# A change to a kernel

A Trainium2 kernel in raw Bass. Each change is traced through the code before it is run; then its result is given, and at the end why.

## The inputs

From the reference program:

~~~python
D_MODEL = 1024
BATCH = 1
SEQ = 512
DEPTH = 1
DEC_BATCH = 8
DEC_SEQ = 4
PAST_LEN = 4096
PAGE_SIZE = 128
D_RNN = D_MODEL
N_LRU_BLOCKS = 16
LRU_BLOCK = D_RNN // N_LRU_BLOCKS
LRU_CONV_W = 4
LRU_C = 8.0
D_CONV = D_MODEL
CONF_CONV_W = 31
N_EXPERTS = 16
N_GROUPS = 4
EXPERTS_PER_GROUP = N_EXPERTS // N_GROUPS
TOP_K = 2
D_EXPERT = D_MODEL // 2
N_IN = 2 * D_RNN + 2 * D_CONV + 2 * D_MODEL
SPLITS = [D_RNN, 2 * D_RNN, 2 * D_RNN + D_CONV, 2 * D_RNN + 2 * D_CONV, 2 * D_RNN + 2 * D_CONV + D_MODEL]
RMS_EPS = 1e-6
LN_EPS = 1e-5
kernel_name = 'hawk_conformer_moe_adaln_step'
~~~

The reference program's inputs, by name, type and shape:

~~~text
x_prompt: float32 [1, 512, 1024]
x_sample: float32 [8, 4, 1024]
state_lru_h: float32 [1, 8, 1024]
state_lru_conv: float32 [1, 8, 3, 1024]
state_conf_conv: float32 [1, 8, 30, 1024]
c_prompt: float32 [1, 1024]
c_sample: float32 [8, 1024]
w_ada: float32 [1, 1024, 6144]
b_ada: float32 [1, 6144]
g_mix: float32 [1, 1024]
g_ffn: float32 [1, 1024]
w_in: float32 [1, 1024, 6144]
b_in: float32 [1, 6144]
lru_conv_w: float32 [1, 4, 1024]
lru_conv_b: float32 [1, 1024]
lru_wa: float32 [1, 16, 64, 64]
lru_ba: float32 [1, 1024]
lru_wx: float32 [1, 16, 64, 64]
lru_bx: float32 [1, 1024]
lru_lambda: float32 [1, 1024]
w_lru_o: float32 [1, 1024, 1024]
conf_conv_w: float32 [1, 31, 1024]
conf_conv_b: float32 [1, 1024]
conf_ln_g: float32 [1, 1024]
conf_ln_b: float32 [1, 1024]
w_conf_o: float32 [1, 1024, 1024]
w_out: float32 [1, 1024, 1024]
w_router: float32 [1024, 16]
b_router: float32 [16]
w_gate: float32 [1, 16, 1024, 512]
w_up: float32 [1, 16, 1024, 512]
w_down: float32 [1, 16, 512, 1024]
g_final: float32 [1024]
~~~

## The kernel

This version passes the check below. Parts that the changes do not touch are left out, as marked.

~~~python
from contextlib import ExitStack
import concourse.bass as bass
from concourse import mybir
F32 = mybir.dt.float32
F32R = mybir.dt.float32r
BF16 = mybir.dt.bfloat16
I32 = mybir.dt.int32
ALU = mybir.AluOpType
ACT = mybir.ActivationFunctionType
AX = mybir.AxisListType.X
P = 128
D = 1024
# ... lines 13 to 21 left out
GC = 4
GW = GC * P
# ... lines 24 to 41 left out
G_U, G_GATE, G_CA, G_CB, G_BL, G_BC = 0, 2, 4, 6, 8, 10
def weight_stream():
    s = [("in", g) for g in (G_CA, G_CB, G_CA + 1, G_CB + 1, G_U, G_U + 1, G_GATE, G_GATE + 1)]
    s += [("in", G_BC), ("co", 0), ("in", G_BC + 1), ("co", 1)]
    s += [("in", G_BL), ("lo", 0), ("in", G_BL + 1), ("lo", 1)]
    return [(kind, g, c) for kind, g in s for c in range(2)]
def build(nc, a):
    stream = weight_stream()
    split_no, split_at = {}, []
    for n, (kind, g, c) in enumerate(stream):
        split_no[n] = len(split_at)
        split_at.append(n)
    HW = GW // 2
    PIECE = KC * HW
    with ExitStack() as ctx:
# ... lines 57 to 92 left out
        def carve(region, at, dims):
# ... lines 94 to 96 left out
            v = region[:, at:at + n]
# ... lines 98 to 104 left out
        ada_w = [[carve(x, at, (KC, 2 * P)) for x, at in two_of] for two_of in
# ... lines 106 to 126 left out
        tt = carve(region_b, 4352 + 2 * GC * T, (2, T))
        ii = carve(region_b, 4352 + 3 * GC * T - 2 * T, (2, T))
# ... lines 129 to 134 left out
        xc = carve(region_d, 4352, (GC, T))
        rec = carve(region_d, 6528, (2, T))
        xc_flat = [region_d[:, 4352 + 2 * h * T:4352 + 2 * (h + 1) * T] for h in range(2)]
        ii_flat, rec_flat = region_b[:, 4352 + 3 * GC * T - 2 * T:4352 + 3 * GC * T], region_d[:, 6528:6528 + 2 * T]
# ... lines 139 to 150 left out
        bg = [carve(region_e, m * T, (T,)) for m in range(GC - 1)] + [carve(region_d, 7616, (T,))]
# ... lines 152 to 185 left out
        hst = sb("hst", [P, 2, GC * NS])
# ... lines 187 to 198 left out
        mod_scr = nc.dram_tensor("mod_scr", (NSEQ, 6 * D), F32, kind="Internal").ap()
        hf_scr = nc.dram_tensor("hf_scr", (T, D), F32, kind="Internal").ap()
        acc_scr = nc.dram_tensor("acc_scr", (T + CAP, D), F32, kind="Internal").ap()
# ... lines 202 to 234 left out
        w_lo_ok = sem("w_lo_ok")
# ... lines 236 to 296 left out
        z_ok = sem("z_ok")
        last_tr = sem("last_tr")
# ... lines 299 to 348 left out
        ov_pe = sem("ov_pe")
        ov_dve = sem("ov_dve")
        ov_act = sem("ov_act")
        ov_st = sem("ov_st")
        ov_done = sem("ov_done")
        hot_ok = sem("hot_ok")
        row_lo_ok = sem("row_lo_ok")
        sum_ps = sem("sum_ps")
        fin_dve = sem("fin_dve")
        fin_act = sem("fin_act")
        gain_ok = sem("gain_ok")
        fin_rstd = sem("fin_rstd")
        fin_ok = sem("fin_ok")
        outs_done = sem("outs_done")
        last_out = sem("last_out")
        hrow_out = sem("hrow_out")
        y_out = [sem(f"y_out{s}") for s in range(2)]
        def cols(w, g):
            return w[0].rearrange("(k p) n -> p k n", p=P)[:, :, g * GW:(g + 1) * GW]
        source = {"in": a["w_in"], "co": a["w_conf_o"], "lo": a["w_lru_o"]}
        piece_of = {key_n: n for n, key_n in enumerate(stream)}
        x_p, x_s = a["x_prompt"][0], a["x_sample"].rearrange("s t d -> (s t) d")
        def x_rows(t):
            return x_s if t == NT - 1 else x_p[t * P:(t + 1) * P, :]
        work = []
        for g in (G_CA, G_CB, G_CA + 1, G_CB + 1, G_U, G_U + 1, G_GATE, G_GATE + 1):
            work += [("in", g, m) for m in range(GC)]
            if g == G_GATE + 1:
                work += [("mean", 0, 0)]
        for h, w in ((0, "co"), (1, "co"), (0, "lo"), (1, "lo")):
            g = (G_BC if w == "co" else G_BL) + h
            for m in range(GC):
                work += [("in", g, m)]
# ... lines 382 to 392 stand in the diff
        ada_after = {3 + c: c for c in range(2 * KC)}
        ada_done = 4 * KC
        units = []
        for e in range(NE + 1):
            if e < NE:
                units += [(w, e, c) for w in ("gate", "up") for c in range(2)]
            if e:
                units += [("down", e - 1, c) for c in range(2)]
        unit_no = {x: n for n, x in enumerate(units)}
        def hi_slot(n):
            return slot[n % SLOTS][:, 0, :]
        def lo_slot(n):
            return slot[n % SLOTS][:, 1, :]
        def raw_slot(n):
            return unit_raw[(n + 2) % RAWS]
        def last_use(n):
            kind, g, c = stream[n]
# ... lines 410 to 416 stand in the diff
            return ps[:, bank(n):bank(n) + 2, 0:HALF]
        def drained(eng, n):
            if n < 0:
                return
            if by_act[n]:
                eng.wait_ge(pair_act, sum(by_act[:n + 1]))
            else:
                eng.wait_ge(pair_dve, n + 1 - sum(by_act[:n + 1]))
        def two(v):
            return v.rearrange("p (h t) -> p h t", h=2)
        def seqs(v):
            return v.rearrange("p (s t) -> p s t", s=NS)
        def sum_banks(t):
            first = (2, 5, 0)[t % 3]
            return [first, first + 1], ps[0:TILES[t], first:first + 2, :]
        def x_bank(t):
            return (0, 2, 4, 0, 2)[t]
        class Chain:
            def __init__(self, eng, s):
                self.eng, self.s, self.n = eng, s, 0
            def do(self, ins):
                ins.then_inc(self.s, 1)
                self.n += 1
                return ins
            def wait(self):
                self.eng.wait_ge(self.s, self.n)
            def wait_but_one(self):
                self.eng.wait_ge(self.s, self.n - 1)
            def link(self, ins):
                self.do(ins)
                self.wait()
        LAST_DMAS = (1 + NS) + (1 + NS)
        block = ctx.enter_context(nc.Block())
        @block.sync
        def _(sp):
            def load(n):
                kind, g, c = stream[n]
                if n >= 2:
                    sp.wait_ge(w_lo_ok, n - 1)
                sp.dma_start(raw[n % 2], source[kind][0].rearrange("(k p) n -> p k n", p=P)
# ... lines 457 to 474 left out
            load_ada(0)
            load_ada(1)
            load_ada(2)
            load(1)
            sp.wait_ge(ada_k, KC)
            sp.wait_ge(x_tr, 2)
            load_ada(3)
            load(2)
            sp.wait_ge(zeroed, 5)
            for r in (1, 2):
                load_bias(r)
            sp.wait_ge(ada_k, 3 * KC)
            sp.dma_start(glu_s, a["conv_states"].rearrange("p (k s t) -> p k s t", k=KC, s=NS)).then_inc(states_in, 16)
            load(3)
            for c in range(2):
                load_ada_more(c)
            for w, src in zip(gate_w, (a["lru_wa"], a["lru_wx"])):
                for b in range(2):
                    sp.dma_start(w[64 * b:64 * b + 64, :, 64 * b:64 * b + 64],
                                 src[0].rearrange("(c b) i j -> b i c j", b=2)[b]).then_inc(bd_in, 16)
            sp.dma_start(wr[:, :, :], a["w_router"].rearrange("(p k) n -> p k n", p=P)).then_inc(bd_in, 16)
            sp.dma_start(br[:, :], a["b_router"].rearrange("(o n) -> o n", o=1).to_broadcast([P, NE]))\
              .then_inc(bd_in, 16)
            for i in range(1, KC):
                if i >= 2:
                    load(2 + i)
                sp.dma_start(acc_scr[(i - 1) * 96:i * 96, :], zero_row[0:96, :]).then_inc(y_clear, 16)
                load_ada_more(2 * i)
                load_ada_more(2 * i + 1)
            sp.dma_start(a["ccs"][0, :, 0:W30 - TS, :], a["state_conf_conv"][0, :, TS:W30, :])\
              .then_inc(outs_done, 16)
            def store_mod(r):
                sp.wait_ge(ada_ok, r)
# ... lines 508 to 514 stand in the diff
                    store_mod(1)
                if n == 13:
                    store_mod(2)
            sp.wait_ge(last_sb, 1)
            sp.dma_start(a["ccp"][0, 0], last_glu[0:W30, :]).then_inc(last_out, 16)
            for s in range(NS):
                sp.dma_start(a["ccs"][0, s, W30 - TS:, :], last_glu[W30 + TS * s:W30 + TS * (s + 1), :])\
                  .then_inc(last_out, 16)
            sp.wait_ge(last_sb, 2)
            sp.dma_start(a["lcp"][0, 0], last_u[0:W3, :]).then_inc(last_out, 16)
            for s in range(NS):
                r = W3 + TS * (s + 1)
                sp.dma_start(a["lcs"][0, s], last_u[r - W3:r, :]).then_inc(last_out, 16)
            for n in range(rows_at, len(stream)):
                load(n)
            sp.wait_ge(mod_store, 16 * 8)
            def spread(dst, j, done):
                src = mod_scr[:, j * D:(j + 1) * D]
                sp.dma_start(dst[:, 0, :], src[0:1, :].to_broadcast([P, D])).then_inc(done, 16)
                sp.dma_start(dst[0:TSAMP, 1, :], src[1:NSEQ, :].unsqueeze(1).to_broadcast([NS, TS, D]))\
                  .then_inc(done, 16)
            sp.wait_ge(last_out, 16 * LAST_DMAS)
            sp.wait_ge(z_ok, 4)
            spread(sh2_bc, 3, bc_in)
            sp.wait_ge(z_lo_ok, 2)
            sp.dma_start(wo[0], cols(a["w_out"], 0)).then_inc(wo_full[0], 16)
            sp.wait_ge(w_lo_ok, len(split_at))
            sp.dma_start(wo[1], cols(a["w_out"], 1)).then_inc(wo_full[1], 16)
            sp.wait_ge(pairs, place[("in", G_BL + 1, GC - 1)] + 1)
            spread(gt1_bc, 2, bc_in)
            spread(g2_bc, 4, bc_in)
            sp.wait_ge(last_sb, 3)
            sp.dma_start(a["hp"][0], last_h[0:1, :]).then_inc(hrow_out, 16)
            sp.dma_start(a["hs"][0], last_h[TS:TS * NS + 1:TS, :]).then_inc(hrow_out, 16)
            sp.wait_ge(pairs, len(work))
# ... lines 550 to 603 left out
        def _(pool):
            g = nc.gpsimd
            ch = Chain(pool, pool_step)
            ch.do(g.memset(ident[:, :], 0.0))
            ch.do(g.memset(tri[:, :], 0.0))
            ch.wait()
# ... lines 610 to 641 left out
            def gate_glu(k):
                n = place[("in", G_CB + k // GC, k % GC)]
                pool.wait_ge(pair_act, sum(by_act[:n + 1]))
                g.tensor_tensor(glu[:, k, W30:], glu[:, k, W30:], sg[:, k % 2, :], ALU.mult).then_inc(conv_ok, 1)
            def split_lo(q):
                pool.wait_ge(w_hi_ok, q + 1)
                g.tensor_tensor(w_lo[:, q % 2], raw[split_at[q] % 2], w_hi[:, q % 2].bitcast(F32), ALU.subtract)\
                 .then_inc(w_lo_ok, 1)
# ... lines 650 to 676 left out
            gate_glu(1)
            split_lo(4)
            gate_glu(2)
            split_lo(5)
            gate_glu(3)
            products(1)
            split_lo(6)
            products(2)
            split_lo(7)
            gate_glu(4)
            split_lo(8)
            gate_glu(5)
            products(3)
            gate_glu(6)
            split_lo(9)
            gate_glu(7)
            pool.wait_ge(y_clear, 16 * (KC - 1))
            g.memset(u[:, :, 0:W3], 0.0).then_inc(us_ok, 1)
            products(4)
            for k in range(1, 4):
                add_block(k)
            split_lo(10)
            split_lo(11)
            products(5)
            add_block(4)
            split_lo(12)
            split_lo(13)
            products(6)
            add_block(5)
            split_lo(14)
            split_lo(15)
            products(7)
            add_block(6)
            split_lo(16)
# ... lines 711 to 718 stand in the diff
                pool.wait_ge(hf_dve, t + 1)
                if t == 0:
                    pool.wait_ge(bc_in, 16 * 6)
                if t < NT - 1:
                    hk = hf[0:n, t % 2, :].rearrange("p (k q) -> p k q", k=KC)
                    g.tensor_tensor(hk, hk, sh2_bc[0:n, t // 4, :].rearrange("p (q k) -> p k q", k=KC), ALU.add)\
                     .then_inc(hf_sum, 1)
                pool.wait_ge(hf_sum, t + 1)
                g.dma_start(hf_scr[t * P:t * P + n, :], hf[0:n, t % 2, :]).then_inc(hf_store[t % 2], 16)
            pool.wait_ge(hf_store[0], 16 * 3)
            pool.wait_ge(hf_store[1], 16 * 2)
            def gather(e, s):
                g.indirect_dma_start(out=xg[s], out_offset=None, in_=hf_scr,
                                     in_offset=bass.IndirectOffsetOnAxis(ap=idx_i[:, e:e + 1], axis=0),
                                     bounds_check=T - 1, oob_is_err=False)\
                 .then_inc(xg_full[s], 16)
            def store(e, s):
                if e:
                    pool.wait_ge(y_store[1 - s], 16 * ((e + 1) // 2))
                g.indirect_dma_start(out=acc_scr, out_offset=bass.IndirectOffsetOnAxis(ap=idx_i[:, e:e + 1], axis=0),
                                     in_=yb[0:CAP, s, :], in_offset=None, bounds_check=T - 1, oob_is_err=False,
                                     compute_op=ALU.add).then_inc(y_store[s], 16)
            pool.wait_ge(lg_ps, NT)
            g.tensor_copy(tok6[:, :, :, 0:2], tokid[:, :, :].unsqueeze(2).to_broadcast([P, NT, NE, 2])).then_inc(tok_ok, 1)
            ch.link(g.iota(tok_tmp, pattern=[[1, T]], base=0, channel_multiplier=0))
            g.tensor_copy(iota_tok, tok_tmp).then_inc(tok_ok, 1)
            for e in range(NE - 2 + XGS):
                if e < NE:
                    if e >= XGS:
                        pool.wait_ge(xgt_ps, e - XGS + 1)
                    pool.wait_ge(idx_ok, e + 1)
                    gather(e, e % XGS)
                if e >= XGS:
                    pool.wait_ge(y_act, e - XGS + 1)
# ... lines 753 to 784 left out
        def _(act):
# ... lines 786 to 800 left out
            act.wait_ge(rms_ask, 1)
            s_.activation(nt1[:, :], ssq[:, :], ACT.Sqrt).then_inc(rms_sqrt, 1)
            act.wait_ge(rstd_ok, 1)
            def xt_copy(t):
                act.wait_ge(x_tr, t + 1)
                s_.activation(hm[:, :, t * P:t * P + TILES[t]],
                              ps[:, x_bank(t):x_bank(t) + 2, :].rearrange("p b (k c) -> p (b k) c", c=P)
                              [:, :, 0:TILES[t]], ACT.Copy).then_inc(xt_act, 1)
            def split_hi(q):
                n = split_at[q]
                act.wait_ge(raw_full[n % 2], 16 * (n // 2 + 1))
                if q >= 2:
                    act.wait_ge(pairs, last_use(split_at[q - 2]) + 1)
                s_.activation(w_hi[:, q % 2], raw[n % 2], ACT.Copy).then_inc(w_hi_ok, 1)
            xt_copy(0)
            split_hi(0)
            xt_copy(2)
            xt_copy(4)
            act.wait_ge(xt_dve, 2)
            act.wait_ge(xt_act, 3)
            for b in range(4):
                act.wait_ge(modt_ok, b + 1)
                k = 2 * b + 1
                s_.activation(hm[:, k, 0:TP], hm[:, k, 0:TP], ACT.Identity, bias=modt[:, k, 0:1],
                              scale=amod[:, k, 0:1]).then_inc(hm_odd, 1)
                act.wait_ge(samples_ok, b + 1)
                act.wait_ge(hm_even, b + 1)
                s_.activation(hm_hi[:, k - 1, :], hm[:, k - 1, :], ACT.Copy).then_inc(hm_hi_ok, 1)
                act.wait_ge(hm_odd, b + 1)
                s_.activation(hm_hi[:, k, :], hm[:, k, :], ACT.Copy).then_inc(hm_hi_ok, 1)
                if b == 2:
                    split_hi(1)
            act.wait_ge(sp_ask, 1)
# ... lines 834 to 839 stand in the diff
                    bias = rt[:, k, R_BIN + g // 2:R_BIN + g // 2 + 1]
                    if g in (G_CA, G_CA + 1):
                        ins = s_.activation(two(glu[:, k, W30:]), pair(n), ACT.Identity, bias=bias)
                    elif g in (G_CB, G_CB + 1):
                        if k >= 2:
                            act.wait_ge(conv_ok, k - 1)
                        ins = s_.activation(two(sg[:, k % 2, :]), pair(n), ACT.Sigmoid, bias=bias)
                    elif g in (G_U, G_U + 1):
                        if k == 0:
                            act.wait_ge(y_clear, 16 * (KC - 1))
                        ins = s_.activation(two(u[:, k, W3:]), pair(n), ACT.Identity, bias=bias)
                    elif g in (G_GATE, G_GATE + 1):
                        ins = s_.activation(two(z[:, k, :]), pair(n), ACT.Gelu_apprx_tanh, bias=bias)
                    else:
                        if m == 0 and g == G_BL + 1:
                            act.wait_ge(merged_ok, GC)
                        elif m == 0 and g != G_BC:
                            act.wait_ge(pair_dve, GC if g == G_BC + 1 else 2 * GC)
# ... lines 858 to 866 stand in the diff
                    ins = s_.activation(two(ii[:, m % 2, :]), pair(n), ACT.Sigmoid, bias=rt[:, k, R_BX:R_BX + 1])
                elif kind == "mean":
                    ins = s_.activation(two(ln_mean), pair(n), ACT.Copy, scale=1.0 / D)
                elif kind == "var":
                    ins = s_.activation(two(ln_rstd), pair(n), ACT.Sqrt, bias=eps_ln[:, :], scale=1.0 / D)
                ins.then_inc(pair_act, 1)
            def squares():
                act.wait_ge(last_tr, 1)
                for k in range(KC):
                    act.wait_ge(cent_ok, k // GC + 1)
                    s_.activation(ln_sq[:, k, :], dc[:, k, :], ACT.Square).then_inc(sq_ok, 1)
            def first_taps(k):
                act.wait_ge(conv_ok, k + 1)
                act.wait_ge(conv_new, 1)
                if k >= 2:
                    act.wait_ge(dc_ok, k - 1)
                taps = rt[:, k, R_CW:R_CW + 2]
                ins = s_.activation(dc[:, k, 0:TP], glu[:, k, 0:TP], ACT.Identity, bias=rt[:, k, R_CB:R_CB + 1],
                                    scale=taps[:, 0:1])
                if k < KC - 1:
                    ins = s_.activation(odd[k], glu[:, k, 1:1 + TP], ACT.Copy, scale=taps[:, 1:2])
                ins.then_inc(tap_ok, 1)
            taps_after = {6: 1, 8: 2, 10: 3, 13: 4, 17: 5, 20: 6, 22: 7}
            def decay(p):
                act.wait_ge(sp_ok, 1)
                act.wait_ge(pair_act, sum(by_act[:place[("i", p // 2, 2 * (p % 2) + 1)] + 1]))
                for c in range(2):
                    s_.activation(rec[:, c, :], tt[:, c, :], ACT.Exp, scale=sp8n[:, 2 * p + c:2 * p + c + 1])
                for c in range(2):
                    ins = s_.activation(tt[:, c, :], tt[:, c, :], ACT.Tanh, scale=sp4[:, 2 * p + c:2 * p + c + 1])
                ins.then_inc(t_ok, 1)
                act.wait_ge(fall_ok, p + 1)
                s_.activation(tt, tt, ACT.Sqrt).then_inc(sqrt_ok, 1)
                xp = xc[:, 2 * (p % 2):2 * (p % 2) + 2, :]
                s_.activation(xp, xp, ACT.Identity, bias=ones[:, 0:1], scale=-1.0).then_inc(decay_ok, 1)
            act.wait_ge(consts, 4)
            for n in range(len(work)):
                if not by_act[n]:
                    for q in split_after.get(n, ()):
                        split_hi(q)
                    continue
                kind, g, m = work[n]
                if (kind, g, m) == ("in", G_BC, 0):
                    squares()
                if (kind, g, m) == ("in", G_BC, 3):
                    for k in range(KC + 1):
                        if k < KC:
                            act.wait_ge(ln_ok, k + 1)
                            s_.activation(dc[:, k, :], dc[:, k, :], ACT.Silu, bias=rt[:, k, R_LNB:R_LNB + 1],
                                          scale=rt[:, k, R_LNG:R_LNG + 1]).then_inc(sn_ok, 1)
                        if k:
                            act.wait_ge(sn_ok, k)
                            s_.activation(dc_hi[:, k - 1, :], dc[:, k - 1, :], ACT.Copy).then_inc(dc_hi_ok, 1)
                drain(n)
                for q in split_after.get(n, ()):
# ... lines 922 to 928 stand in the diff
                        hs = slice(h * GC, (h + 1) * GC)
                        s_.activation(z_hi[:, hs], z[:, hs], ACT.Copy).then_inc(z_hi_ok, 1)
                if (kind, g, m) == ("in", G_BC, 3):
                    decay(0)
                if kind == "i" and m % 2 and (g, m) != (0, 1):
                    decay(2 * g + m // 2)
            def unit_high(n):
                act.wait_ge(unit_full[(n + 2) % RAWS], 16 * (n // RAWS + 1))
                if n >= SLOTS:
                    act.wait_ge(unit_used, n - SLOTS + 1)
                elif n >= 2:
                    act.wait_ge(out_ps, 2 * NT)
                s_.activation(hi_slot(n), raw_slot(n), ACT.Copy).then_inc(unit_hi, 1)
            def hft_half(t):
                n = TILES[t]
                act.wait_ge(hft_tr, t + 1)
                if t >= 2:
                    act.wait_ge(lg_ps, t - 1)
                s_.activation(hft[:, t % 2, 4:KC, 0:n],
                              ps[:, 5, :].rearrange("p (k c) -> p k c", k=4)[:, :, 0:n], ACT.Copy).then_inc(hft_act, 1)
            for t in range(NT):
                n = TILES[t]
                act.wait_ge(x1_ok, t + 1)
                if t:
                    act.wait_ge(ssq_ok, NT + t)
                s_.activation(yb[0:n, 1, :], x1[0:n, t, :], ACT.Square, accum_out=ssq[0:n, t:t + 1]).then_inc(ssq_ok, 1)
                if t:
                    hft_half(t - 1)
                act.wait_ge(rms_ask, t + 2)
                s_.activation(nt1[0:n, t:t + 1], ssq[0:n, t:t + 1], ACT.Sqrt).then_inc(rms_sqrt, 1)
                if t in (2, 3):
                    unit_high(t - 2)
            s_.activation(spt[:, 1, 0:1], eps_ln[:, :], ACT.Exp)
# ... lines 962 to 1010 left out
            s_.activation(xgt_hi[:, 0:GC, :], ps[:, 4, :].rearrange("p (k c) -> p k c", k=DE // P), ACT.Copy)\
# ... lines 1012 to 1049 left out
        def _(pe):
# ... lines 1051 to 1085 left out
            def first_part(n, k0, k1):
                kind, g, m = work[n]
                q = split_no[piece_of[(kind, g, m // 2)]]
                pe.wait_ge(w_lo_ok, q + 1)
                for k in range(k0, k1):
# ... lines 1091 to 1122 left out
            def chunk_split(n, q, m, x_hi, x_lo):
                for k in range(KC):
                    if x_hi is z_hi and k % GC == 0:
                        pe.wait_ge(z_lo_ok, k // GC + 1)
# ... lines 1127 to 1135 left out
            def rows_out(src, cols0, n, done):
                for k in range(KC):
                    ins = tr(ps[0:n, 4 + k // 4, (k % 4) * P:(k % 4 + 1) * P], src[:, k, cols0:cols0 + n], ident[:, :])
                ins.then_inc(last_tr, 1)
            for n, (kind, g, m) in enumerate(work):
                if n < 3:
                    continue
                if kind in ("in", "co", "lo"):
                    f = piece_of[(kind, g, m // 2)]
                    pe.wait_ge(w_lo_ok, split_no[f] + 1)
                    drained(pe, n - 2)
                    if kind == "in":
                        ins = chunk_split(n, split_no[f], m % 2, hm_hi, hm_lo)
                    elif kind == "lo":
# ... lines 1150 to 1153 left out
                elif kind in ("r", "i"):
                    drained(pe, n - 2)
                    pe.wait_ge(xc_ok, g * GC + m + 1)
                    for h in range(2):
                        ins = mm(ps[:, bank(n) + h, 0:HALF], gate_w[kind == "i"][:, g * GC + m, :],
                                 xc[:, m, h * HALF:(h + 1) * HALF], start=True, stop=True)
                    ins.then_inc(pairs, 1)
                elif kind == "mean":
# ... lines 1162 to 1168 left out
                elif kind == "var":
# ... lines 1170 to 1177 left out
                if (kind, g, m) == ("in", G_U, GC - 1):
# ... lines 1179 to 1183 left out
                if (kind, g, m) == ("lo", 0, 0):
                    pe.wait_ge(last_sb, 2)
                    rows_out(hlast, 0, 33, 2)
            drained(pe, len(work) - 1)
            drained(pe, len(work) - 2)
# ... lines 1189 to 1276 left out
            def gate_up(e):
                pe.wait_ge(xgt_act, e + 1)
                pe.wait_ge(xgt_dve, e + 1)
                for b, kind in enumerate(("gate", "up")):
                    for c in range(2):
                        n = unit_no[(kind, e, c)]
# ... lines 1283 to 1296 left out
            def down_half(e, c, hi, lo, first):
# ... lines 1298 to 1301 left out
                for k in range(2):
                    for x, w in ((hi, w_h), (lo, w_h), (hi, w_l)):
# ... lines 1304 to 1390 left out
        def _(dve):
# ... lines 1392 to 1397 left out
            def newton(n, lo, hi):
                r, q, w = rstd[0:n, lo:hi], nt1[0:n, lo:hi], ssq[0:n, lo:hi]
# ... lines 1400 to 1425 left out
            def modulation(b):
# ... lines 1427 to 1433 left out
                ch.do(v.tensor_tensor(modt[:, ks, :], turned[:, 0:2, 0:NSEQ], row(R_BSH), ALU.add))
# ... lines 1435 to 1437 left out
            for b in range(4):
# ... lines 1439 to 1445 left out
                ch.do(v.tensor_tensor(samples, samples, per_step(amod[:, ks, 1:]), ALU.mult))
                hm_scale(2 * b)
                ch.wait()
# ... lines 1449 to 1470 left out
            def conformer(k):
                dve.wait_ge(conv_ok, k + 1)
                acc = (dc[:, k, 0:TP], odd[k])
                if k == 0:
                    ch.do(v.tensor_scalar(acc[0], glu[:, k, 0:TP], rt[:, k, R_CW:R_CW + 1], rt[:, k, R_CB:R_CB + 1],
                                          ALU.mult, ALU.add))
                if k in (0, KC - 1):
                    ch.do(v.tensor_scalar(acc[1], glu[:, k, 1:1 + TP], rt[:, k, R_CW + 1:R_CW + 2], None, ALU.mult))
# ... lines 1479 to 1481 left out
                for j in range(2, 31):
                    ch.wait_but_one()
                    ch.do(v.scalar_tensor_tensor(acc[0] if j == 30 else sums[j % 2], glu[:, k, j:j + TP],
                                                 rt[:, k, R_CW + j:R_CW + j + 1],
                                                 acc[j % 2] if j < 4 else sums[j % 2], ALU.mult, ALU.add))
                ch.wait()
                ch.do(v.tensor_tensor(acc[0], acc[0], sums[1], ALU.add))
# ... lines 1489 to 1493 left out
            def lru_bias(k):
                m = k % GC
                n = place[("in", G_U + k // GC, k % GC)]
                dve.wait_ge(pair_act, sum(by_act[:n + 1]))
                dve.wait_ge(us_ok, KC + 1)
                ch.do(v.tensor_copy(u_s[:, k, :, W3:], seqs(u[:, k, W3 + TP:])))
                ch.link(v.tensor_scalar(xc[:, m, 0:TP], u[:, k, 0:TP], rt[:, k, R_LW:R_LW + 1], rt[:, k, R_LB:R_LB + 1],
                                        ALU.mult, ALU.add))
                ch.do(v.tensor_scalar(seqs(xc[:, m, TP:]), u_s[:, k, :, 0:TS], rt[:, k, R_LW:R_LW + 1],
                                      rt[:, k, R_LB:R_LB + 1], ALU.mult, ALU.add))
            def lru_tap(k, j):
                acc, acs = xc[:, k % GC, 0:TP], seqs(xc[:, k % GC, TP:])
                w = rt[:, k, R_LW + j:R_LW + j + 1]
                ch.wait()
                ch.do(v.scalar_tensor_tensor(acc, u[:, k, j:j + TP], w, acc, ALU.mult, ALU.add))
                ins = v.scalar_tensor_tensor(acs, u_s[:, k, :, j:j + TS], w, acs, ALU.mult, ALU.add)
                if j < 3:
                    ch.do(ins)
                else:
                    ins.then_inc(xc_ok, 1)
            def lru_conv(k):
                lru_bias(k)
                for j in range(1, 4):
                    lru_tap(k, j)
            def first_step(x):
                return x[:, :, TP:].rearrange("p m (s t) -> p m s t", s=NS)[:, :, :, 0]
            def lru_pair(p):
                return xc[:, 2 * (p % 2):2 * (p % 2) + 2, :]
            def lru_1(p):
                last = place[("i", p // 2, 2 * (p % 2) + 1)]
                dve.wait_ge(pair_act, sum(by_act[:last + 1]))
                ch.link(v.tensor_tensor(ii, ii, lru_pair(p), ALU.mult))
            def lru_2(p):
                dve.wait_ge(t_ok, p + 1)
                v.scalar_tensor_tensor(lru_pair(p), rec, 1.0, tt, ALU.add, ALU.mult).then_inc(fall_ok, 1)
            def lru_3(p):
                dve.wait_ge(sqrt_ok, p + 1)
                ch.link(v.scalar_tensor_tensor(tt, rec, 1.0, tt, ALU.add, ALU.mult))
                ch.link(v.memset(tt[:, :, 0:1], 1.0))
                ch.link(v.tensor_tensor(ii, ii, tt, ALU.mult))
                dve.wait_ge(decay_ok, p + 1)
                xp = lru_pair(p)
                before = hst[:, 0, 0:2 * NS].rearrange("p (m s) -> p m s", m=2)
# ... lines 1537 to 1543 stand in the diff
                gate = place[("in", G_GATE + p // 2, 2 * (p % 2) + 1)]
                dve.wait_ge(pair_act, sum(by_act[:gate + 1]))
                zz = z[:, 2 * p:2 * p + 2, :]
                v.tensor_tensor(zz, zz, rec, ALU.mult).then_inc(z_ok, 1)
            def last_rows(i, n, bank_rows):
                dve.wait_ge(last_tr, i + 1)
                dst = (last_glu, last_u, last_h)[i]
                if i == 2:
                    dve.wait_ge(z_ok, 4)
                for h in range(2):
                    ins = v.tensor_copy(dst[0:n, h * 512:(h + 1) * 512], ps[0:n, 4 + h, :])
                ins.then_inc(last_sb, 1)
            dve.wait_ge(conv_new, 1)
            for k in range(KC):
                conformer(k)
                if k in (1, 4):
                    mod_finish(1 + k // 4)
            def w_low(q):
                dve.wait_ge(w_lo_ok, q)
                dve.wait_ge(w_hi_ok, q + 1)
                v.tensor_tensor(w_lo[:, q % 2], raw[split_at[q] % 2], w_hi[:, q % 2].bitcast(F32), ALU.subtract)\
                 .then_inc(w_lo_ok, 1)
            n = place[("mean", 0, 0)]
            dve.wait_ge(pair_act, sum(by_act[:n + 1]))
            for h in range(2):
                hs = slice(h * GC, (h + 1) * GC)
                v.tensor_tensor(dc[:, hs], dc[:, hs], ln_mean.unsqueeze(1).to_broadcast([P, GC, T]), ALU.subtract)\
                 .then_inc(cent_ok, 1)
            last_rows(0, 62, 0)
            w_low(17)
            dve.wait_ge(sq_ok, KC)
            ch.link(v.tensor_tensor(ln_sq[:, 0:4], ln_sq[:, 0:4], ln_sq[:, 4:8], ALU.add))
            ch.link(v.tensor_tensor(ln_sq[:, 0:2], ln_sq[:, 0:2], ln_sq[:, 2:4], ALU.add))
            v.tensor_tensor(ln_sq[:, 0], ln_sq[:, 0], ln_sq[:, 1], ALU.add).then_inc(sq_summed, 1)
            dve.wait_ge(mod_store, 16 * 8)
            for k in range(2):
                lru_conv(k)
            n = place[("var", 0, 0)]
            dve.wait_ge(pair_act, sum(by_act[:n + 1]))
            ch.link(v.reciprocal(ln_rstd, ln_rstd))
            for k in range(KC):
                v.tensor_tensor(dc[:, k, :], dc[:, k, :], ln_rstd, ALU.mult).then_inc(ln_ok, 1)
            for k in range(KC):
# ... lines 1587 to 1596 stand in the diff
                dve.wait_ge(pairs, n + 1)
                act_n = place[("in", (G_BC if w == "co" else G_BL) + h, m)]
                dve.wait_ge(pair_act, sum(by_act[:act_n + 1]))
                if w == "co":
                    if k == 0:
                        dve.wait_ge(last_tr, 2)
                    v.tensor_tensor(two(merged[:, k, :]), pair(n), two(bg[m]), ALU.mult).then_inc(pair_dve, 1)
                else:
# ... lines 1605 to 1651 stand in the diff
                if h == 0:
                    last_rows(2, 33, 2)
            dve.wait_ge(x1_in, 16 * NT)
            dve.wait_ge(bc_in, 16 * 6)
            dve.wait_ge(hrow_out, 32)
            dve.wait_ge(last_out, 16 * LAST_DMAS)
            def unit_low(n):
                dve.wait_ge(unit_hi, n + 1)
                v.tensor_tensor(lo_slot(n), raw_slot(n), hi_slot(n).bitcast(F32), ALU.subtract).then_inc(unit_lo, 1)
            def residual_samples():
                dve.wait_ge(out_ps, 2 * NT)
                tmp, xs = yb[0:TSAMP, 0, :], x1[0:TSAMP, NT - 1, :]
                for j in range(4):
                    ch.do(v.tensor_copy(tmp[:, j * 2 * P:(j + 1) * 2 * P], ps[TSAMP * j:TSAMP * (j + 1), 0, 0:2 * P]))
                ch.wait()
                ch.link(v.tensor_tensor(tmp, tmp, gt1_bc[0:TSAMP, 1, :], ALU.mult))
                v.tensor_tensor(xs, xs, tmp, ALU.add).then_inc(x1_ok, 1)
                dve.wait_ge(x1_ok, NT)
            def residual(t):
                if t == NT - 1:
                    residual_samples()
                    return
                n = TILES[t]
                for h in range(2):
                    j = 2 * t + h
                    dve.wait_ge(out_ps, j + 1)
                    tmp = yb[0:n, 0, h * 512:(h + 1) * 512]
                    v.tensor_tensor(tmp, ps[0:n, j % 4, :], gt1_bc[0:n, t // 4, h * 512:(h + 1) * 512], ALU.mult)\
                     .then_inc(x1_half, 1)
                    dve.wait_ge(x1_half, j + 1)
                    xh = x1[0:n, t, h * 512:(h + 1) * 512]
                    ins = v.tensor_tensor(xh, xh, tmp, ALU.add)
                    if h == 0:
                        ch.link(ins)
# ... lines 1686 to 1731 left out
            ch.do(v.tensor_tensor(lg[:, 0:NT - 1, :], ps[:, 6, 0:(NT - 1) * NE].rearrange("p (t e) -> p t e", e=NE),
                                  br[:, :].unsqueeze(1).to_broadcast([P, NT - 1, NE]), ALU.add))
            ch.do(v.tensor_tensor(lg[0:TSAMP, NT - 1, :], ps[0:TSAMP, 6, (NT - 1) * NE:NT * NE], br[0:TSAMP, :], ALU.add))
            ch.wait()
# ... lines 1736 to 1746 left out
            ch.do(v.tensor_tensor(sums2[:, :, 0:3], quad[:, :, 1:4], by(0, 3), ALU.add))
            ch.do(v.tensor_tensor(sums2[:, :, 3:5], quad[:, :, 2:4], by(1, 2), ALU.add))
            ch.do(v.tensor_tensor(sums2[:, :, 5:6], quad[:, :, 3:4], by(2, 1), ALU.add))
            ch.do(v.tensor_tensor(beats[:, :, 0, 0:3], quad[:, :, 1:4], by(0, 3), ALU.is_gt))
            ch.do(v.tensor_tensor(beats[:, :, 1, 0:1], quad[:, :, 0:1], by(1, 1), ALU.is_ge))
            ch.do(v.tensor_tensor(beats[:, :, 1, 1:3], quad[:, :, 2:4], by(1, 2), ALU.is_gt))
            ch.do(v.tensor_tensor(beats[:, :, 2, 0:2], quad[:, :, 0:2], by(2, 2), ALU.is_ge))
            ch.do(v.tensor_tensor(beats[:, :, 2, 2:3], quad[:, :, 3:4], by(2, 1), ALU.is_gt))
            ch.do(v.tensor_tensor(beats[:, :, 3, 0:3], quad[:, :, 0:3], by(3, 3), ALU.is_ge))
            ch.wait()
            h1, gs = gsb[:, 0], gsb[:, 1]
            ch.do(v.tensor_reduce(gs.rearrange("p t g -> p (t g)"), sums2, AX, ALU.max))
            ch.do(v.tensor_reduce(rank.rearrange("p t (g e) -> p (t g) e", e=EG), beats, AX, ALU.add))
# ... lines 1760 to 1771 left out
            ch.do(v.tensor_tensor(key, ps[:, 7, 0:NT * NE].rearrange("p (t e) -> p t e", t=NT), selb[:, :, :], ALU.mult))
# ... lines 1773 to 1847 left out
            for j in range(MORE):
                ch.do(v.tensor_scalar(ovf[:, :, j], cnt[:, :], float(CAP * (j + 1)), None, ALU.is_gt))
            ch.wait()
# ... lines 1851 to 1882 left out
            v.tensor_tensor(xgt_lo[:, 0:GC, :], ps[:, 4, :].rearrange("p (k c) -> p k c", k=DE // P),
                            xgt_hi[:, 0:GC, :].bitcast(F32), ALU.subtract).then_inc(ht_lo_ok, 1)
# ... lines 1885 to 1927 left out
            for t in range(NT + 1):
                if t < NT:
# ... lines 1930 to 1932 left out
                    ch.do(v.tensor_tensor(sum_banks(t)[1], sum_banks(t)[1],
# ... lines 1934 to 1939 left out
                if t < NT:
                    ch.wait()
# ... lines 1942 to 1954 left out
def kernel(**inputs):
# ... lines 1956 to 1960 left out
    for name in _INS:
        x = _np.ascontiguousarray(inputs[name])
        arrays[f"in_{name}"] = x
        aps[name] = nc.dram_tensor(f"in_{name}", x.shape, mybir.dt.from_np(x.dtype), kind="ExternalInput").ap()
    for name, shape in _OUTS:
        aps[name] = nc.dram_tensor(f"out_{name}", shape, F32, kind="ExternalOutput").ap()
    def feed(name, x):
        arrays[f"in_{name}"] = x = _np.ascontiguousarray(x)
        aps[name] = nc.dram_tensor(f"in_{name}", x.shape, mybir.dt.from_np(x.dtype), kind="ExternalInput").ap()
# ... lines 1970 to 1978 left out
~~~

## The check

Each version is built for the chip and then run in the instruction-level simulator with its race detector on. The run must end, and the outputs must be finite and agree with the reference within bounds. A version can fail by a data race, a semaphore race, a deadlock, NaN or inf, wrong values, a read of memory that it has not written, or a refusal by the build. The simulator fills memory that was never written with NaN and refuses most reads of bytes that still belong to an earlier tile.

## Change 1, to the kernel above

~~~diff
--- before.py
+++ after.py
@@ -382,11 +382,12 @@
                 if (h, w, m) == (0, "co", 2):
                     work += [("var", 0, 0)]
                     work += [(x, 0, c) for c in range(2) for x in ("r", "i")]
-                if (h, w, m) == (1, "co", 2):
-                    work += [(x, 1, c) for c in range(2) for x in ("r", "i")]
+                if (h, w) == (1, "co") and m in (0, GC - 1):
+                    k0 = 2 if m == 0 else GC
+                    work += [(x, k // GC, k % GC) for k in (k0, k0 + 1) for x in ("r", "i")]
             for m in range(GC):
                 work += [(w, h, m)]
-                if (h, w, m) in ((0, "co", GC - 1), (1, "co", 0)):
+                if (h, w, m) == (1, "co", 2):
                     work += [(x, h, c) for c in range(2, GC) for x in ("r", "i")]
         by_act = [w[0] not in ("co", "lo") for w in work]
         place = {w: n for n, w in enumerate(work)}
@@ -410,7 +411,10 @@
             return place[(kind, g, 2 * c + 1)]
         split_after = {}
         for q in range(2, len(split_at)):
-            split_after.setdefault(last_use(split_at[q - 2]), []).append(q)
+            at = last_use(split_at[q - 2])
+            if work[at + 1][0] == "r" and work[at][0] == "in":
+                at += 4
+            split_after.setdefault(at, []).append(q)
         def bank(n):
             return 4 if n == 2 else 2 * (n % 2)
         def pair(n):
@@ -508,7 +512,7 @@
                 for j in range(4):
                     sp.dma_start(mod_scr[:, r * CH + j * GW:r * CH + (j + 1) * GW], mod_r[r][CT * j:CT * j + NSEQ, :])\
                       .then_inc(mod_store, 16)
-            rows_at = piece_of[("in", G_BL, 1)] + 1
+            rows_at = piece_of[("lo", 0, 1)] + 1
             for n in range(10, rows_at):
                 load(n)
                 if n == 11:
@@ -711,8 +715,8 @@
             add_block(KC - 1)
             pool.wait_ge(xc_ok, 2)
             split_lo(18)
-            pool.wait_ge(w_lo_ok, 24)
-            for q in range(24, len(split_at)):
+            pool.wait_ge(w_lo_ok, 27)
+            for q in range(27, len(split_at)):
                 split_lo(q)
             for t in range(NT):
                 n = TILES[t]
@@ -834,6 +838,10 @@
             s_.activation(spt[:, 1, :], spt[:, 0, :], ACT.Exp, scale=-1.0).then_inc(sp_exp, 1)
             def drain(n):
                 kind, g, m = work[n]
+                if kind == "r":
+                    act.wait_ge(last_tr, 1)
+                    if (g * GC + m) % 2 == 0 and g + m:
+                        act.wait_ge(z_ok, (g * GC + m) // 2)
                 act.wait_ge(pairs, n + 1)
                 if kind == "in":
                     k = (g % 2) * GC + m
@@ -858,9 +866,6 @@
                         ins = s_.activation(two(bg[m]), pair(n), ACT.Sigmoid, bias=bias)
                 elif kind == "r":
                     k = g * GC + m
-                    act.wait_ge(last_tr, 1)
-                    if k % 2 == 0 and k:
-                        act.wait_ge(z_ok, k // 2)
                     ins = s_.activation(two(tt[:, m % 2, :]), pair(n), ACT.Sigmoid, bias=rt[:, k, R_BA:R_BA + 1])
                 elif kind == "i":
                     k = g * GC + m
@@ -922,7 +927,7 @@
                     split_hi(q)
                 if n in taps_after:
                     first_taps(taps_after[n])
-                if (kind, g, m) == ("in", G_BL, 1):
+                if (kind, g, m) == ("in", G_BL, 0):
                     act.wait_ge(pairs, place[("co", 1, GC - 1)] + 1)
                     for h in range(2):
                         act.wait_ge(z_ok, 2 * h + 2)
@@ -1537,7 +1542,9 @@
                 ch.link(v.tensor_tensor(before, first_step(xp), rt[:, 2 * p:2 * p + 2, R_H0:R_H0 + NS], ALU.mult))
                 ch.do(v.tensor_tensor(first_step(ii), first_step(ii), before, ALU.add))
                 ch.do(v.memset(first_step(xp), 0.0))
-                ch.link(v.memset(xp[:, :, 0:1], 0.0))
+                ch.do(v.memset(xp[:, :, 0:1], 0.0))
+            def lru_scan(p):
+                ch.wait()
                 ch.link(v.tensor_tensor_scan(rec_flat, xc_flat[p % 2], ii_flat, 0.0, ALU.mult, ALU.add))
             def lru_4(p):
                 ch.do(v.tensor_copy(hlast[:, 2 * p:2 * p + 2, :], rec[:, :, TP - 1:]))
@@ -1587,10 +1594,12 @@
                 dve.wait_ge(dc_hi_ok, k + 1)
                 v.tensor_tensor(dc_lo[:, k, :], dc[:, k, :], dc_hi[:, k, :].bitcast(F32), ALU.subtract)\
                  .then_inc(dc_lo_ok, 1)
-                if k % 4:
-                    lru_tap(2 + k // 4, k % 4)
-                else:
-                    lru_bias(2 + k // 4)
+                if k in (1, 3):
+                    lru_bias(2 + k // 2)
+                if k == 5:
+                    lru_tap(2, 1)
+            lru_tap(2, 2)
+            lru_tap(2, 3)
             def gated(w, h, m):
                 n = place[(w, h, m)]
                 k = h * GC + m
@@ -1605,47 +1614,57 @@
                     v.tensor_tensor(two(bg[m]), pair(n), two(bg[m]), ALU.mult).then_inc(pair_dve, 1)
                     drained(dve, n)
                     v.tensor_tensor(merged[:, k, :], merged[:, k, :], bg[m], ALU.add).then_inc(merged_ok, 1)
+            gated("co", 0, 0)
             w_low(19)
             lru_1(0)
-            gated("co", 0, 0)
+            lru_tap(3, 1)
             lru_2(0)
+            lru_tap(3, 2)
+            lru_tap(3, 3)
             gated("co", 0, 1)
             lru_3(0)
             gated("co", 0, 2)
+            w_low(20)
+            lru_scan(0)
             lru_4(0)
-            w_low(20)
             gated("co", 0, 3)
             dve.wait_ge(z_ok, 1)
             lru_conv(4)
+            lru_conv(5)
             lru_1(1)
-            lru_conv(5)
+            w_low(21)
             lru_2(1)
-            w_low(21)
             lru_3(1)
+            lru_scan(1)
             lru_4(1)
+            w_low(22)
             dve.wait_ge(z_ok, 2)
             for k in range(6, KC):
                 lru_conv(k)
             lru_1(2)
+            w_low(23)
+            gated("co", 1, 0)
             lru_2(2)
-            w_low(22)
             lru_3(2)
+            lru_scan(2)
+            gated("co", 1, 1)
             lru_4(2)
-            gated("co", 1, 0)
-            w_low(23)
+            w_low(24)
+            gated("co", 1, 2)
             lru_1(3)
             lru_2(3)
-            gated("co", 1, 1)
+            gated("co", 1, 3)
             lru_3(3)
+            lru_scan(3)
             lru_4(3)
+            w_low(25)
             dve.wait_ge(z_ok, 4)
-            last_rows(1, 35, 1)
-            gated("co", 1, 2)
-            gated("co", 1, 3)
             for h in range(2):
                 dve.wait_ge(z_hi_ok, h + 1)
                 hs = slice(h * GC, (h + 1) * GC)
                 v.tensor_tensor(z_lo[:, hs], z[:, hs], z_hi[:, hs].bitcast(F32), ALU.subtract).then_inc(z_lo_ok, 1)
+            w_low(26)
+            last_rows(1, 35, 1)
             for h in range(2):
                 for m in range(GC):
                     gated("lo", h, m)
~~~

### Trace

1. The diff, in order.
   - `work`: gate items move. Those for k=2,3 go after `in G_BC+1` m=0, k=4,5 after m=3, and k=6,7 after `co 1 2`.
   - `split_after`: a split whose last use stands before an `r` item is put 4 items later.
   - `rows_at`: 26 becomes 28.
   - Pool starts at split 27 instead of 24.
   - ACT `drain`: the waits of `r` on `last_tr` and `z_ok` move ahead of the `pairs` wait.
   - The `z_hi` copy starts after `in G_BL 0` instead of `in G_BL 1`.
   - `lru_3` loses its scan to `lru_scan`, and its last `link` becomes `do`.
   - The taps of k=2,3 are spread differently.
   - The DVE sequence of `gated`, `w_low` and `lru_*` is reordered. `w_low(24..26)` are new, and `last_rows(1)` comes later.

2. Item numbers. The first 32 items are `in`, and mean is 32. Then `in G_BC` 0-2 are 33-35, var is 36, r/i of k=0,1 are 37-40, and `in G_BC 3` is 41. `co 0 0..3` are 42-45. `in G_BC+1 0` is 46, r/i of k=2,3 are 47-50, and `in` m=1,2,3 are 51-53. r/i of k=4,5 are 54-57, and `co 1 0..2` are 58-60. r/i of k=6,7 are 61-64, and `co 1 3` is 65. `in G_BL` is 66-69, `lo 0` 70-73, `in G_BL+1` 74-77, `lo 1` 78-81. Each of the 8 gate pairs appears once: k0=2 gives (0,2),(0,3), and k0=4 gives (1,0),(1,1). The condition at `(1,"co",2)` has h=1 and gives (1,2),(1,3). `place` has no lost key.

3. Weight pieces. There are 32: `in G_BC` 16,17, `co 0` 18,19, `in G_BC+1` 20,21, `co 1` 22,23, `in G_BL` 24,25, `lo 0` 26,27, then 28-31. Is every `split_lo` issued once? Pool does 16 and 18, DVE does 17 and 19..26, and Pool does 27..31 behind `pool.wait_ge(w_lo_ok, 27)`. None is missing or doubled. `w_low(q)` waits for `w_lo_ok >= q`, and Pool's 27 waits for all before it, so the mixed increments stay in order. Split 18 on Pool follows `xc_ok >= 2`, which DVE raises after `w_low(17)`, as before.

4. ACT positions of `split_hi(q)`. q=19 comes after 41, 20 after 43, 21 after 45 and 22 after 51. For q=23 the last use of 21 is 53, and item 54 is an `r`, so it moves to 57. q=24 comes after 59, 25 after 65, 26 after 67, 27 after 69, 28 after 71, up to 31 after 77. The order is rising, and `work[at + 1]` reaches at most 78. Each split still waits for `pairs` past the last use of q-2, so a `w_hi` or `w_lo` half is not overwritten early.

5. Deadlock, first stretch. `gated("co",0,0)` needs item 42, hence piece 18 (Pool) and item 40 drained by ACT; both are available. `w_low(19)` needs `split_hi(19)` after 41, before `decay(0)`. Its load needs `w_lo_ok >= 18`, which is met. `decay(0)` waits for `fall_ok` 1 from `lru_2(0)`, whose own wait is `t_ok` 1, raised first. `gated` 43 and 44 need pieces 18 and 19, done. `w_low(20)` needs ACT at 43, which is past `decay(0)`. Item 45 is free.

6. Middle. ACT at 46 waits for `pair_dve >= 4`, which four gated calls supply. Item 47 needs `z_ok` 1 from `lru_4(0)` and `xc_ok` 3, raised before `gated` 42; item 49 needs `xc_ok` 4 from `lru_tap(3,3)`. `lru_1(1)` needs items through 50. `w_low(21)` needs ACT at 45. `lru_2(1)` needs `decay(1)` after 50. `w_low(22)` needs ACT at 51, and PE 51 uses piece 20. Item 54 needs `z_ok` 2 and `xc_ok` 5, both given earlier. `lru_1(2)` needs 57. `w_low(23)` needs `split_hi(23)` after 57, ahead of `decay(2)`, so it does not wait on `lru_2(2)`. `gated` 58 needs piece 22, done.

7. Last stretch. 59 needs 57 drained. `w_low(24)` needs ACT at 59, past `decay(2)`, whose `fall_ok` 3 came earlier. 60 needs piece 23, done. Item 61 needs `z_ok` 3 from `lru_4(2)`, before it. `lru_1(3)` needs 64, whose PE work needs 60 and 62 drained. `gated` 65 follows `lru_2(3)`. `w_low(25)` needs ACT at 65, past `decay(3)`. Then 66 has piece 24 and `pair_dve` 8; ACT's `z_hi` copy needs `pairs` 66 and `z_ok` 4, all available.

8. Does `w_low(26)` hang on SP? `load(26)` and `load(27)` now come before `sp.wait_ge(last_sb, 2)` because `rows_at` is 28. `load(27)` needs `w_lo_ok` 26, raised by `w_low(25)`. `split_hi(26)` comes after 67, which needs 65 drained. `last_rows(1)` follows and raises `last_sb` 2. SP then issues 28, and PE after item 70 passes its `last_sb` 2 wait. The suspicion closes.

9. Is the scan ordered without the link? `lru_scan` starts with `ch.wait()`, which waits for all chain increments, both memsets and the `first_step(ii)` add included. The interposed `gated` and `w_low` do not touch `xc`, `ii` or `rec`: `rec` ends at 6528+1088=7616 where `bg[3]` begins, and T=544.

10. Can `merged` overwrite live `u`? The wait for `last_tr` 2 hints at shared bytes, and the carving is left out. Taps of k=3 now follow `gated` 42. If both start together, `merged[0]` covers columns 0-543 while `u[3]` starts at 3*547=1641, so they are disjoint. `gated` 43 follows `lru_tap(3,3)`. `merged[3]` ends at 2176, and `u[4]` starts at 2188. `gated` 58 comes after `lru_conv(7)`.

11. Buffers of the LRU. `lru_conv(5)` now precedes pair 1 but writes `xc` slot 1, freed by pair 0; pair 1 is in slots 2,3. Slots 2,3 are rewritten only after `z_ok` 2. `tt`, `ii` and `rec` are refilled by ACT only after the matching `z_ok`, with `g + m` nonzero exactly when k is nonzero. Each `lru_tap` begins with `ch.wait()`, and `lru_bias(3)` precedes its taps. Bias k=2 stands at loop k=1, bias 3 at k=3.

12. `z_hi` is earlier, but its readers' hazard is guarded by `pairs` 66, so dc operands of `co` are consumed, and its two halves wait for `z_ok` 2 and `z_ok` 4, so the LRU is finished with the half of `z` that each copies. `z_lo` waits for `z_hi_ok`. `last_rows(1)` reads banks 4,5 later; `bank(n)` uses only 0-3 here, and the next printed writer of 4,5, `rows_out(hlast)`, waits for `last_sb` 2. The Trainium skill's page on PSUM makes different banks safe together. The aliasing of `last_u` is left out.

13. No fault was followed to a failure. The riskiest new access is `w_low(26)` with its raw piece, closed by `rows_at = piece_of[("lo", 0, 1)] + 1`. What remains is unseen region carving. The forecast is a pass.

Verdict before the run: it passes the check (chance of passing: 86 in 100).

### Result

The version passed the check. It also gave the right result on a Trainium2 chip.

## Why change 1 passed

A near version deadlocked:

~~~text
DeadlockException: Deadlock detected!
simulate(): machine quiescent with 8 timeline(s) still parked — deadlock:
  Core 0: ACT waits for SP, SP waits for DVE, DVE waits for ACT.
  The program has branches, so an instruction said to be still to come may never run.
  Core 0: ACT is stuck at I-1384 (EventSemaphore, just before kernel.py:818): raw_full0 (Sem100) is 208 and must be >= 224. SP I-221 (DMACopy, kernel.py:460) would add 16, but comes 9 instructions after I-211, where SP is stuck; 2 more instructions would add to it.
[cut]
~~~

From that version to this one:

~~~diff
--- before.py
+++ after.py
@@ -513,5 +513,5 @@
                     sp.dma_start(mod_scr[:, r * CH + j * GW:r * CH + (j + 1) * GW], mod_r[r][CT * j:CT * j + NSEQ, :])\
                       .then_inc(mod_store, 16)
-            rows_at = piece_of[("in", G_BL, 1)] + 1
+            rows_at = piece_of[("lo", 0, 1)] + 1
             for n in range(10, rows_at):
                 load(n)
~~~

The fragile place is the order of weight loads against row stores on the SP queue. DVE now runs `w_low(26)` before `last_rows(1, 35, 1)`, and only that call raises `last_sb` to 2. `w_low(26)` waits for `w_hi_ok` 27, so ACT must finish `split_hi(26)`, which waits for `raw_full[0]` to reach 16 * (26 // 2 + 1) = 224. Load 26 must therefore not stand behind SP's `sp.wait_ge(last_sb, 2)`.

`rows_at = piece_of[("lo", 0, 1)] + 1` is 28, so loads 10 to 27 are issued ahead of both row waits. Load 26 itself needs only `w_lo_ok` 25, which `w_low(24)` supplies.

The near version had 26 there and stopped at load 25. Thirteen even loads, 0 to 24, give 208, the value in the message; ACT needs 224. SP waits for DVE, likely at `last_sb` 2, DVE for ACT, likely at `w_hi_ok` 27, and ACT for SP. The two further increments named fit loads 28 and 30.

The rule comes from the code's waits and the message: an engine's queue does not pass a wait that it cannot meet, so a load behind it cannot feed the engine that must release it.

The trace in hindsight. Step 8 decided it: it traced `load(26)`, `split_hi(26)`, `w_low(26)` and `last_rows(1)` and found that `rows_at` 28 puts the load ahead of the `last_sb` 2 wait. That is the line whose older value deadlocked. Step 10 rested on left-out lines: that `merged` and `u` share a base, and the 547-column rows of `u`. Step 12 left the aliasing of `last_u` open. The simulator pass shows that neither gave a reported race or a wrong value in this version; the chip run, a separate result, was right too.

To carry over. When work on one engine is moved ahead of the step that releases another queue's wait, check that every load this work needs is issued on that queue before the wait, and count the load's semaphore value for the last piece.
